# Two-block trunk of attention with pooling, mLSTM and convolutional feed-forward layers

A Trainium2 kernel in Tile, and a series of changes to it. Each change is traced through the code, then its result is given.

The kernel runs four layers over a resident activation `x`: attention with pooling, a feed-forward layer, an mLSTM and a second feed-forward layer. `Stream` loads weight chunks on the sync queue and splits each into a high and a low `F32R` part, and TensorE accumulates three partial products in PSUM. In the attention layer `Weave` interleaves generators with the projections: each `tick` advances a modelled time and traces one step of the first due entry, which fixes the written order. Slots come from rotating tags, among them two each of `pr`, `pt`, `qt`, `q0` and `mm` and four of `ps`; dependencies and slot releases order the engines.

## The inputs

The reference program's inputs, by name, type and shape:

~~~text
x: float32 [1, 256, 2048]
norm_mix: float32 [2, 2048]
norm_ffn: float32 [2, 2048]
w_in_ab: float32 [1, 2048, 3072]
pool_w: float32 [1, 4, 128, 128]
pool_scale: float32 [1, 512]
q_norm: float32 [1, 128]
k_norm: float32 [1, 128]
w_out_ab: float32 [1, 2048, 2048]
w_in_c: float32 [1, 2048, 8224]
b_gate_c: float32 [1, 32]
h_norm_c: float32 [1, 2048]
w_out_c: float32 [1, 2048, 2048]
w_up: float32 [2, 2048, 11264]
conv_w: float32 [2, 3, 11264]
conv_b: float32 [2, 11264]
w_down: float32 [2, 5632, 2048]
~~~

## The kernel

This version passes the check below.

~~~python
from contextlib import ExitStack
import numpy as np
import concourse.bass as bass
import concourse.tile as tile
from concourse import mybir
from concourse._compat import with_exitstack
F32 = mybir.dt.float32
F32R = mybir.dt.float32r
AF = mybir.ActivationFunctionType
ALU = mybir.AluOpType
AX = mybir.AxisListType
PSUM = bass.MemoryType.PSUM
P = 128
D = 2048
S = 256
KT = D // P
GRID_W = 64
THETA = 10000.0
EPS = 1e-6
HD = 128
HEADS = 12
KVH = 4
GROUP = HEADS // KVH
WINDOWS = (2, 4, 8, 16)
MH = 8
MD = 256
DFF = 5632
FT = DFF // P
FCH = [8, 8, 8, 8, 8, 4]
CH = 8
NEG = -1.0e30
ATT_PARTS = [[4 + h for h in range(8)], [0, 1, 2, 3], [4 + h for h in range(8, 12)]]
ML_PARTS = [list(range(12)), list(range(12, 16))]
C_GAIN = 0
C_ID = 64
C_ONE = C_ID + P
C_CONV = C_ONE + P
C_PSC = C_CONV + 2 * 88 * 4
C_HN = C_PSC + 4
NC_ALL = C_HN + 16
A_QN = 0
A_COS = A_QN + 512
A_PW = A_COS + 512
A_INV = A_PW + 512
NC_ATT = A_INV + 1024
M_MSK = 0
M_BG = M_MSK + 512
NC_ML = M_BG + 32
class Stream:
    def __init__(self, nc, wpool, spool, srcs, load_ahead, split_ahead):
        self.nc, self.wpool, self.spool, self.srcs = nc, wpool, spool, srcs
        self.la, self.sa = load_ahead, split_ahead
        self.w, self.hl = {}, {}
        self.n_load = self.n_split = self.at = 0
    def _load(self):
        i = self.n_load
        w = self.wpool.tile([P, CH * P], F32, tag="w", name=f"w{i}")
        self.nc.sync.dma_start(w, self.srcs[i])
        self.w[i] = w
        self.n_load += 1
    def _split(self):
        i = self.n_split
        w = self.w.pop(i)
        hl = self.spool.tile([P, 2, CH * P], F32R, tag="hl", name=f"hl{i}")
        self.nc.scalar.copy(hl[:, 0, :], w)
        self.nc.vector.tensor_sub(hl[:, 1, :], w, hl[:, 0, :].bitcast(F32))
        self.hl[i] = hl
        self.n_split += 1
    def ahead(self, i):
        n = len(self.srcs)
        while self.n_load < min(n, i + self.la + 1):
            if self.n_load >= self.n_split + self.la - self.sa + 1:
                self._split()
            self._load()
        while self.n_split < min(n, i + self.sa + 1):
            self._split()
    def next(self):
        i = self.at
        self.ahead(i)
        self.at += 1
        return self.hl.pop(i)
class Weave:
    def __init__(self):
        self.t, self.q = 0.0, []
    def add(self, gen, delay=0.0):
        e = [self.t + delay, gen]
        self.q.append(e)
        return e
    def _run(self, e):
        try:
            e[0] = self.t + next(e[1])
        except StopIteration:
            self.q.remove(e)
    def tick(self, dt):
        self.t += dt
        for e in self.q:
            if e[0] <= self.t:
                self._run(e)
                break
    def until(self, done):
        while self.q and not done():
            e = min(self.q, key=lambda e: e[0])
            self.t = max(self.t, e[0])
            self._run(e)
@with_exitstack
def trunk(ctx: ExitStack, tc: tile.TileContext, xT, call, catt, cml, wgate, weights, out):
    nc = tc.nc
    v, a, g, pe = nc.vector, nc.scalar, nc.gpsimd, nc.tensor
    def pool(name, bufs, **kw):
        return ctx.enter_context(tc.tile_pool(name=name, bufs=bufs, **kw))
    cp = pool("const", 1)
    xp = pool("xres", 1)
    actp = pool("act", 1)
    wp = pool("wraw", 6)
    sp = pool("wsplit", 4)
    smp = pool("small", 2)
    sm1 = pool("small1", 1)
    mmp = pool("mm", 2, space=PSUM)
    psp = pool("ps", 4, space=PSUM)
    cst = cp.tile([P, NC_ALL], F32, tag="call", name="cst")
    a.dma_start(cst[:, :C_CONV], call[:, :C_CONV])
    x = xp.tile([P, KT, S], F32, tag="x", name="x")
    st = Stream(nc, wp, sp, weights, 5, 2)
    for i in range(4):
        nc.sync.dma_start(x[:, 4 * i : 4 * i + 4, :], xT[:, 4 * i : 4 * i + 4, :])
        st.n_load < 3 and st._load()
    a.dma_start(cst[:, C_CONV:], call[:, C_CONV:])
    wv = Weave()
    ident = cst[:, C_ID : C_ID + P]
    ones = cst[:, C_ONE : C_ONE + P]
    def gain(n, k):
        c = C_GAIN + n * KT + k
        return cst[:, c : c + 1]
    def mm(out_, lhsT, rhs, start, stop):
        pe.matmul(out_, lhsT, rhs, start=start, stop=stop, skip_group_check=True)
    def rsqrt(ss, n, scale, name):
        t = smp.tile([P, n], F32, tag=f"rv{n}", name=f"rv_{name}")
        v.tensor_scalar(t, ss, scale, EPS, ALU.mult, ALU.add)
        y = smp.tile([P, n], F32, tag=f"ry{n}", name=f"ry_{name}")
        g.tensor_tensor(y, t, mhalf[:, :n], ALU.pow)
        e = smp.tile([P, n], F32, tag=f"re{n}", name=f"re_{name}")
        v.tensor_mul(e, y, y)
        v.tensor_mul(e, e, t)
        v.tensor_scalar(e, e, -0.5, 1.5, ALU.mult, ALU.add)
        v.tensor_mul(e, e, y)
        return e
    mhalf = cp.tile([P, 8], F32, tag="mhalf", name="mhalf")
    v.memset(mhalf, -0.5)
    class Norm:
        def __init__(self, n):
            self.n = n
            self.xx = actp.tile([P, KT, 2, S], F32R, tag="A", name=f"xx{n}")
            self.acc = sm1.tile([P, S], F32, tag="acc", name=f"acc{n}")
            self.done = 0
        def add(self, k, cnt):
            n = self.n
            for j in range(k, k + cnt):
                a.activation(self.xx[:, j, 0, :], x[:, j, :], AF.Copy, scale=gain(n, j))
                v.scalar_tensor_tensor(
                    self.xx[:, j, 1, :], x[:, j, :], gain(n, j),
                    self.xx[:, j, 0, :].bitcast(F32), ALU.mult, ALU.subtract)
                if self.done == 0:
                    a.activation(self.acc, x[:, j, :], AF.Square)
                else:
                    sq = smp.tile([P, S], F32, tag="sq", name=f"sq{n}_{j}")
                    a.activation(sq, x[:, j, :], AF.Square)
                    g.tensor_add(self.acc, self.acc, sq)
                self.done += 1
        def finish(self):
            n = self.n
            pt = psp.tile([P, 512], F32, tag="ps", name=f"nps{n}")
            for t in range(2):
                mm(pt[:, t : t + 1], self.acc[:, t * P : t * P + P], ones[:, 0:1], True, True)
            self.rcol = rsqrt(pt[:, 0:2], 2, 1.0 / D, f"n{n}")
            yield 2.5
            dg = smp.tile([P, 2, P], F32, tag="sq", name=f"dg{n}")
            for t in range(2):
                v.tensor_scalar_mul(dg[:, t, :], ident, self.rcol[:, t : t + 1])
            yield 1.0
            pr = psp.tile([P, 512], F32, tag="ps", name=f"npr{n}")
            mm(pr[:, 0:S], ones, dg.rearrange("p a b -> p (a b)"), True, True)
            self.R = sm1.tile([P, S], F32, tag="R", name=f"R{n}")
            v.tensor_copy(self.R, pr[:, 0:S])
        def finish_now(self):
            for _ in self.finish():
                pass
    def stat_group(act, kts, name):
        ps = mmp.tile([P, 2, 2, S], F32, tag="mm", name=name)
        stat_part(ps, act, kts, True, True)
        return ps
    def stat_part(ps, act, kts, first, last):
        n = len(kts)
        hl = None
        for i, k in enumerate(kts):
            if i % 4 == 0:
                hl = st.next()
            src = act(k)
            for m in range(2):
                c = ((i % 4) * 2 + m) * P
                mm(ps[:, m].rearrange("p a b -> p (a b)"), hl[:, 0, c : c + P],
                   src.rearrange("p a b -> p (a b)"), first and i == 0, False)
                mm(ps[:, m, 1, :], hl[:, 1, c : c + P], src[:, 0, :], False, last and i == n - 1)
            wv.tick(0.645)
    def mov_group(act, name):
        ps = mmp.tile([P, 2, 512], F32, tag="mm", name=name)
        hl = None
        for k in range(KT):
            if k % 2 == 0:
                hl = st.next()
            src = act(k)
            c = (k % 2) * 512
            for t in range(2):
                xh, xl = src[:, 0, t * P : t * P + P], src[:, 1, t * P : t * P + P]
                mm(ps[:, t, :], xh, hl[:, 0, c : c + 512], k == 0, False)
                mm(ps[:, t, :], xh, hl[:, 1, c : c + 512], False, False)
                mm(ps[:, t, :], xl, hl[:, 0, c : c + 512], False, k == KT - 1)
            wv.tick(1.29)
        return ps
    def gather(tp, ps, name):
        tb = tp.tile([P, 2, S], F32, tag="tb", name=f"tb_{name}")
        a.copy(tb, ps[:, :, 1, :])
        v.tensor_add(tb, ps[:, :, 0, :], tb)
        return tb
    def bc(ap, n):
        return ap.unsqueeze(1).to_broadcast([ap.shape[0], n, ap.shape[1]])
    def out_proj(cat, norm, tp, name, parts, ready):
        pss = [mmp.tile([P, 2, 2, S], F32, tag="mm", name=f"op{name}_{i}") for i in range(2)]
        for i, kts in enumerate(parts):
            ready(i)
            for ps in pss:
                stat_part(ps, cat, kts, i == 0, i == len(parts) - 1)
        for d2 in range(KT // 2):
            ps = pss[d2] if d2 < 2 else stat_group(cat, sum(parts, []), f"op{name}_{d2}")
            u = gather(tp, ps, f"op{name}_{d2}")
            xs = x[:, 2 * d2 : 2 * d2 + 2, :]
            g.tensor_add(xs, xs, u)
            norm.add(2 * d2, 2)
    def attention_layer(norm, nxt):
        with ExitStack() as es:
            def lp(name, bufs):
                return es.enter_context(tc.tile_pool(name=name, bufs=bufs, reuse_waits="tile"))
            kp, tp, t1p = lp("att_c", 1), lp("att_t", 2), lp("att_1", 1)
            kc = tp.tile([P, A_PW], F32, tag="rot", name="katt")
            a.dma_start(kc, catt[:, :A_PW])
            catb = [actp.tile([P, 8, 2, S], F32R, tag=f"B{i}", name=f"cat{i}") for i in range(2)]
            def cat(k):
                return catb[k // 8][:, k % 8]
            tab = kp.tile([P, 4, 2, P], F32, tag="tab", name="tab")
            for i in range(4):
                gn = kc[:, A_QN + i * P : A_QN + (i + 1) * P]
                tr = kc[:, A_COS + (i % 2) * 2 * P : A_COS + (i % 2 + 1) * 2 * P]
                g.tensor_mul(tab[:, i], tr.rearrange("p (t d) -> p t d", t=2), bc(gn, 2))
            def block(ps, ti, dst, name):
                rot = tp.tile([P, 2, 512], F32, tag="rot", name=f"rot_{name}")
                q0s, t2s = [], []
                for t in range(2):
                    q0 = tp.tile([P, 512], F32, tag="q0", name=f"q0_{name}{t}")
                    a.activation(q0, ps[:, t, :], AF.Copy, scale=norm.rcol[:, t : t + 1])
                    g.tensor_mul(rot[:, t, :].rearrange("p (h d) -> p h d", h=4),
                                 q0.rearrange("p (h d) -> p h d", h=4), bc(tab[:, ti, t], 4))
                    t2 = t1p.tile([P, 512], F32, tag=f"qt2{t}", name=f"qt2_{name}{t}")
                    q4 = q0.rearrange("p (h a b c) -> p h a b c", h=4, a=2, b=2)
                    o4 = t2.rearrange("p (h a b c) -> p h a b c", h=4, a=2, b=2)
                    gs = tab[:, ti + 1, t].rearrange("p (a b c) -> p a b c", a=2, b=2)
                    for b in range(2):
                        gb = gs[:, :, b, :].unsqueeze(1).to_broadcast([P, 4, 2, 32])
                        v.tensor_mul(o4[:, :, :, b, :], q4[:, :, :, 1 - b, :], gb)
                    q0s.append(q0)
                    t2s.append(t2)
                for t in range(2):
                    (g, v)[t].tensor_add(rot[:, t, :], rot[:, t, :], t2s[t])
                for t in range(2):
                    g.tensor_mul(q0s[t], q0s[t], q0s[t])
                yield 2.5
                ss = smp.tile([P, 8], F32, tag="qss", name=f"qss_{name}")
                def scales():
                    for t in range(2):
                        v.tensor_reduce(ss[:, 4 * t : 4 * t + 4], q0s[t].rearrange("p (h d) -> p h d", h=4),
                                        AX.X, ALU.add)
                    return rsqrt(ss, 8, 1.0 / HD, f"q{name}")
                rq = None
                if name == "k":
                    rq = scales()
                    yield 4.0
                    for t in range(2):
                        r4 = rot[:, t, :].rearrange("p (h d) -> p h d", h=4)
                        v.tensor_mul(r4, r4, rq[:, 4 * t : 4 * t + 4].unsqueeze(2).to_broadcast([P, 4, P]))
                    yield 2.5
                for h2 in range(2):
                    tr = psp.tile([P, 2, S], F32, tag="ps", name=f"tr_{name}{h2}")
                    for h in range(2):
                        for t in range(2):
                            c = (2 * h2 + h) * P
                            pe.transpose(tr[:, h, t * P : t * P + P], rot[:, t, c : c + P], ident)
                    d = dst(h2)
                    a.copy(d[:, 0], tr)
                    v.tensor_sub(d[:, 1], tr, d[:, 0].bitcast(F32))
                    if rq is None:
                        rq = scales()
                    yield 0.6
                return rq
            def head(h, qt, hh, kt, vt, rq):
                kv = h // GROUP
                sc = psp.tile([P, 2, S], F32, tag="ps", name=f"sc{h}")
                for t in range(2):
                    q_h = qt[:, 0, hh, t * P : t * P + P]
                    q_l = qt[:, 1, hh, t * P : t * P + P]
                    mm(sc[:, t, :], q_h, kt[:, 0, kv, :], t == 0, False)
                    mm(sc[:, t, :], q_h, kt[:, 1, kv, :], False, False)
                    mm(sc[:, t, :], q_l, kt[:, 0, kv, :], False, t == 1)
                mx = smp.tile([P, 2], F32, tag="mx", name=f"mx{h}")
                v.tensor_reduce(mx, sc, AX.X, ALU.max)
                sl = rq[:, :, h % 4]
                v.scalar_tensor_tensor(mx, mx, -1.0, sl, ALU.mult, ALU.mult)
                pr = tp.tile([P, 2, S], F32, tag="pr", name=f"pr{h}")
                sm = smp.tile([P, 2], F32, tag="sm", name=f"sm{h}")
                for t in range(2):
                    a.activation(pr[:, t, :], sc[:, t, :], AF.Exp, bias=mx[:, t : t + 1], scale=sl[:, t : t + 1],
                                 accum_out=sm[:, t : t + 1])
                v.reciprocal(sm, sm)
                for t in range(2):
                    a.activation(pr[:, t, :], pr[:, t, :], AF.Copy, scale=sm[:, t : t + 1])
                yield 5.0
                tr = psp.tile([P, 2, S], F32, tag="ps", name=f"ptr{h}")
                for s_ in range(2):
                    for t in range(2):
                        pe.transpose(tr[:, s_, t * P : t * P + P], pr[:, t, s_ * P : s_ * P + P], ident)
                pt = tp.tile([P, 2, 2, S], F32R, tag="pt", name=f"pt{h}")
                a.copy(pt[:, 0], tr)
                v.tensor_sub(pt[:, 1], tr, pt[:, 0].bitcast(F32))
                yield 3.5
                while "v" not in done:
                    yield 1.0
                ov = psp.tile([P, 2, S], F32, tag="ps", name=f"ov{h}")
                for s_ in range(2):
                    v_h = vt[:, 0, s_, kv * P : kv * P + P]
                    v_l = vt[:, 1, s_, kv * P : kv * P + P]
                    mm(ov[:, 0, :], v_h, pt[:, 0, s_, :], s_ == 0, False)
                    mm(ov[:, 0, :], v_h, pt[:, 1, s_, :], False, False)
                    mm(ov[:, 0, :], v_l, pt[:, 0, s_, :], False, s_ == 1)
                c = cat(4 + h)
                a.copy(c[:, 0, :], ov[:, 0, :])
                v.tensor_sub(c[:, 1, :], ov[:, 0, :], c[:, 0, :].bitcast(F32))
                done.add(h)
            def xx(k):
                return norm.xx[:, k]
            done = set()
            kt = kp.tile([P, 2, 4, S], F32R, tag="kt", name="kt")
            vt = kp.tile([P, 2, 2, 512], F32R, tag="vt", name="vt")
            def k_block(ps):
                fin = norm.finish()
                yield next(fin)
                yield from block(ps, 2, lambda h2: kt[:, :, 2 * h2 : 2 * h2 + 2, :], "k")
                yield from fin
            def q_block(ps, qb, gap):
                qt = [tp.tile([P, 2, 2, S], F32R, tag="qt", name=f"qt{qb}{i}") for i in range(2)]
                rq = yield from block(ps, 0, lambda h2: qt[h2], f"q{qb}")
                rs = smp.tile([P, 8], F32, tag="rs", name=f"rs{qb}")
                v.tensor_scalar_mul(rs, rq, HD ** -0.5)
                rs = rs.rearrange("p (t h) -> p t h", t=2)
                for hh in range(4):
                    wv.add(head(qb * 4 + hh, qt[hh // 2], hh % 2, kt, vt, rs), 1.0 + gap * hh)
            def pool_group(ps, g2):
                if g2 == 0:
                    pw = tp.tile([P, 4, P], F32, tag="rot", name="pw")
                    a.dma_start(pw.rearrange("p g d -> p (g d)"), catt[:, A_PW : A_PW + 512])
                    inv = tp.tile([P, 4, S], F32, tag="rot", name="inv")
                    a.dma_start(inv.rearrange("p g d -> p (g d)"), catt[:, A_INV:])
                    pool_c.extend((pw, inv))
                pw, inv = pool_c
                u = gather(tp, ps, f"pool{g2}")
                v.tensor_mul(u, u, bc(norm.R, 2))
                yield 0.6
                mss = []
                for j in range(2):
                    gi = 2 * g2 + j
                    w = WINDOWS[gi]
                    eng = (v, g)[gi == 2]
                    pad = tp.tile([P, S + 16], F32, tag="q0", name=f"pad{gi}")
                    g.memset(pad, 0.0)
                    g.tensor_copy(pad[:, 8 : 8 + S], u[:, j, :])
                    n, ln = 1, S + 16
                    cur = pad
                    while n < w:
                        nx = t1p.tile([P, S + 16], F32, tag=("w", f"qt2{j}")[n.bit_length() % 2],
                                      name=f"w{gi}_{n}")
                        ln -= n
                        eng.tensor_add(nx[:, :ln], cur[:, :ln], cur[:, n : n + ln])
                        cur, n = nx, 2 * n
                    o = 8 - w // 2
                    ms = tp.tile([P, S], F32, tag="pr", name=f"ms{gi}")
                    eng.tensor_mul(ms, cur[:, o : o + S], inv[:, gi])
                    eng.tensor_sub(ms, ms, u[:, j, :])
                    mss.append(ms)
                    yield 1.0
                yield 3.0
                py = psp.tile([P, 2, S], F32, tag="ps", name=f"py{g2}")
                for j in range(2):
                    gi = 2 * g2 + j
                    mm(py[:, j, :], pw[:, gi, :], mss[j], True, True)
                    ys = tp.tile([P, S], F32, tag="pr", name=f"ys{gi}")
                    a.activation(ys, py[:, j, :], AF.Copy, scale=cst[:, C_PSC + gi : C_PSC + gi + 1])
                    c = cat(gi)
                    a.copy(c[:, 0, :], ys)
                    v.tensor_sub(c[:, 1, :], ys, c[:, 0, :].bitcast(F32))
                done.add(f"pool{g2}")
            wv.add(k_block(mov_group(xx, "kproj")), 1.0)
            wv.add(q_block(mov_group(xx, "qproj0"), 0, 4.5))
            ps = mov_group(xx, "vproj")
            vf = tp.tile([P, 2, 512], F32, tag="rot", name="vf")
            for t in range(2):
                a.activation(vf[:, t, :], ps[:, t, :], AF.Copy, scale=norm.rcol[:, t : t + 1])
            a.copy(vt[:, 0], vf)
            v.tensor_sub(vt[:, 1], vf, vt[:, 0].bitcast(F32))
            done.add("v")
            for qb in (1, 2):
                wv.add(q_block(mov_group(xx, f"qproj{qb}"), qb, (4.5, 3.5)[qb - 1]))
            pool_c = []
            for g2 in range(2):
                wv.add(pool_group(stat_group(xx, list(range(KT)), f"pool{g2}"), g2))
            need = [set(range(8)), {"pool0", "pool1"}, set(range(8, 12))]
            def ready(i):
                wv.until(lambda: need[i] <= done)
            out_proj(cat, nxt, tp, "0", ATT_PARTS, ready)
    def mlstm_layer(norm, nxt):
        with ExitStack() as es:
            def lp(name, bufs):
                return es.enter_context(tc.tile_pool(name=name, bufs=bufs, reuse_waits="tile"))
            kp, tp, t1p = lp("ml_c", 1), lp("ml_t", 2), lp("ml_1", 1)
            kc = kp.tile([P, NC_ML], F32, tag="kc", name="kml")
            a.dma_start(kc, cml)
            wgf = t1p.tile([P, KT, 32], F32, tag="vf", name="wgf")
            a.dma_start(wgf, wgate)
            wg = t1p.tile([P, KT, 2, 32], F32R, tag="at", name="wg")
            a.copy(wg[:, :, 0, :], wgf)
            v.tensor_sub(wg[:, :, 1, :], wgf, wg[:, :, 0, :].bitcast(F32))
            identr = kp.tile([P, P], F32R, tag="identr", name="identr")
            a.copy(identr, ident)
            catb = [actp.tile([P, 8, 2, S], F32R, tag=f"B{i}", name=f"mcat{i}") for i in range(2)]
            def cat(k):
                return catb[k // 8][:, k % 8]
            def xx(k):
                return norm.xx[:, k]
            def gates():
                ps = psp.tile([P, 2, 2, 32], F32, tag="ps", name="gps")
                for k in range(KT):
                    src = norm.xx[:, k]
                    for t in range(2):
                        xh, xl = src[:, 0, t * P : t * P + P], src[:, 1, t * P : t * P + P]
                        first = k == 0 and t == 0
                        mm(ps[:, t].rearrange("p a b -> p (a b)"), xh,
                           wg[:, k].rearrange("p a b -> p (a b)"), first, False)
                        mm(ps[:, t, 1, :], xl, wg[:, k, 0, :], False, k == KT - 1)
                gb = kp.tile([P, 2, 32], F32, tag="gb", name="gb")
                a.copy(gb, ps[:, :, 1, :])
                v.tensor_add(gb, ps[:, :, 0, :], gb)
                gp = kp.tile([P, 2, 2, 40], F32, tag="gp", name="gp")
                v.memset(gp, 0.0)
                bg = kc[:, M_BG : M_BG + 32].rearrange("p (d i h) -> p d i h", d=2, i=2)
                for t in range(2):
                    g4 = gb[:, t, :].rearrange("p (d i h) -> p d i h", d=2, i=2)
                    for i in range(2):
                        for d in range(2):
                            v.scalar_tensor_tensor(
                                gp[:, t, i, d * 32 : d * 32 + 8], g4[:, d, i, :], norm.rcol[:, t : t + 1],
                                bg[:, d, i, :], ALU.mult, ALU.add)
                rows = psp.tile([P, 2, S], F32, tag="ps", name="rows")
                n = 0
                for i in range(2):
                    for t in range(2):
                        mm(rows[0:40, i, t * P : t * P + P], gp[:, t, i, :], ident, n == 0, n == 3)
                        n += 1
                Q = slice(0, 40)
                ra = t1p.tile([40, 4, S], F32, tag="vf", name="rows_a")
                rb = t1p.tile([40, 4, S], F32, tag="at", name="rows_b")
                la, le, ll, B, gg, M, E, on = (r[:, j, :] for r in (ra, rb) for j in range(4))
                f = rows[Q, 1, :]
                a.activation(la, f, AF.Abs)
                a.activation(le, la, AF.Exp, scale=-1.0)
                a.activation(le, le, AF.Ln, bias=1.0)
                v.scalar_tensor_tensor(ll, f, 0.0, le, ALU.min, ALU.subtract)
                v.memset(on, 1.0)
                v.memset(B, 0.0)
                v.memset(M, 0.0)
                v.tensor_tensor_scan(B[0:8], on[0:8], ll[0:8], 0.0, ALU.mult, ALU.add)
                v.tensor_tensor_scan(B[32:40, ::-1], on[32:40], ll[32:40, ::-1], 0.0, ALU.mult, ALU.add)
                v.tensor_sub(gg, rows[Q, 0, :], B)
                v.tensor_tensor_scan(M[0:8], gg[0:8], gg[0:8], 0.0, ALU.max, ALU.max)
                v.tensor_tensor_scan(M[32:40, ::-1], gg[32:40, ::-1], gg[32:40, ::-1], 0.0, ALU.max, ALU.max)
                v.tensor_add(E, B, M)
                a.activation(E, E, AF.Exp, scale=-1.0)
                gr = kp.tile([40, 2, S], F32R, tag="gr", name="gr")
                a.copy(gr[:, 0], gg)
                v.tensor_sub(gr[:, 1], gg, gr[:, 0].bitcast(F32))
                cols = psp.tile([P, 2, 2, 40], F32, tag="ps", name="cols")
                n = 0
                for j, src in enumerate((M, E)):
                    for t in range(2):
                        mm(cols[:, j, t, :], src[:, t * P : t * P + P], ident[0:40, 0:40], n == 0, n == 3)
                        n += 1
                mc = kp.tile([P, 2, 8, 2, 2], F32, tag="mc", name="mc")
                for j in range(2):
                    for t in range(2):
                        for d in range(2):
                            v.tensor_copy(mc[:, j, :, t, d], cols[:, j, t, d * 32 : d * 32 + 8])
                return gr, mc
            def scaled(ps, name, scale, hl):
                u = gather(tp, ps, name)
                v.scalar_tensor_tensor(u, u, scale, bc(norm.R, 2), ALU.mult, ALU.mult)
                if not hl:
                    return u
                r = tp.tile([P, 2, 2, S], F32R, tag=name[0] + "hl", name=f"hl_{name}")
                a.copy(r[:, 0], u)
                v.tensor_sub(r[:, 1], u, r[:, 0].bitcast(F32))
                return r
            blocks = [(0, 0, 0, P, 0), (0, 1, 0, S, P), (1, 0, 0, S, 3 * P), (1, 1, P, P, 5 * P)]
            low = kc[:, M_MSK + P : M_MSK + 2 * P]
            zlow = kc[:, M_MSK : M_MSK + 2 * P]
            upz = kc[:, M_MSK + 2 * P : M_MSK + 4 * P]
            up = kc[:, M_MSK + 2 * P : M_MSK + 3 * P]
            masks = [low, upz, zlow, up]
            def scores(h, q, kk, gr, mc):
                G = psp.tile([P, 2, S], F32, tag="ps", name=f"G{h}")
                for d in range(2):
                    r = d * 32 + h
                    sel = identr[0:40, r : r + 1].to_broadcast([40, P])
                    mm(G[:, d, :], sel, gr[:, 0], d == 0, False)
                    mm(G[:, d, :], sel, gr[:, 1], False, d == 1)
                arg = t1p.tile([P, 6 * P], F32, tag="arg", name=f"arg{h}")
                for (t, d, c, n, o), mk in zip(blocks, masks):
                    v.scalar_tensor_tensor(arg[:, o : o + n], G[:, d, c : c + n], mc[:, 0, h, t, d : d + 1],
                                           mk, ALU.subtract, ALU.min)
                a.activation(arg, arg, AF.Exp)
                qk = psp.tile([P, 2, S], F32, tag="ps", name=f"qk{h}")
                for t in range(2):
                    for e in range(2):
                        q_h, q_l = (q[:, i, e, t * P : t * P + P] for i in range(2))
                        mm(qk[:, t, :], q_h, kk[:, 0, e, :], t == 0 and e == 0, False)
                        mm(qk[:, t, :], q_h, kk[:, 1, e, :], False, False)
                        mm(qk[:, t, :], q_l, kk[:, 0, e, :], False, t == 1 and e == 1)
                den = smp.tile([P, 4], F32, tag="den", name=f"den{h}")
                for i, (t, d, c, n, o) in enumerate(blocks):
                    v.scalar_tensor_tensor(arg[:, o : o + n], qk[:, t, c : c + n], 1.0, arg[:, o : o + n],
                                           ALU.mult, ALU.mult, accum_out=den[:, i : i + 1])
                r = smp.tile([P, 4], F32, tag="denr", name=f"denr{h}")
                v.scalar_tensor_tensor(r, den, -1.0, den, ALU.mult, ALU.max)
                v.tensor_max(r, r, mc[:, 1, h].rearrange("p t d -> p (t d)"))
                v.reciprocal(r, r)
                A = t1p.tile([P, 2, S], F32, tag="Amat", name=f"A{h}")
                v.tensor_scalar_mul(A[:, 0, :], arg[:, P : 3 * P], r[:, 1:2])
                v.scalar_tensor_tensor(A[:, 0, 0:P], arg[:, 0:P], r[:, 0:1], A[:, 0, 0:P], ALU.mult, ALU.add)
                v.tensor_scalar_mul(A[:, 1, :], arg[:, 3 * P : 5 * P], r[:, 2:3])
                v.scalar_tensor_tensor(A[:, 1, P:S], arg[:, 5 * P : 6 * P], r[:, 3:4], A[:, 1, P:S],
                                       ALU.mult, ALU.add)
                tr = psp.tile([P, 2, S], F32, tag="ps", name=f"atr{h}")
                for s_ in range(2):
                    for t in range(2):
                        pe.transpose(tr[:, s_, t * P : t * P + P], A[:, t, s_ * P : s_ * P + P], ident)
                at = t1p.tile([P, 2, 2, S], F32R, tag="at", name=f"at{h}")
                a.copy(at[:, 0], tr)
                v.tensor_sub(at[:, 1], tr, at[:, 0].bitcast(F32))
                return at
            def values(h, at, vt, hh):
                av = psp.tile([P, 2, MD], F32, tag="ps", name=f"av{h}")
                for t in range(2):
                    for s_ in range(2):
                        a_h, a_l = (at[:, i, s_, t * P : t * P + P] for i in range(2))
                        vh, vl = (vt[:, i, s_, hh * MD : hh * MD + MD] for i in range(2))
                        mm(av[:, t, :], a_h, vh, t == 0 and s_ == 0, False)
                        mm(av[:, t, :], a_h, vl, False, False)
                        mm(av[:, t, :], a_l, vh, False, t == 1 and s_ == 1)
                ss = smp.tile([P, 2], F32, tag="hss", name=f"hss{h}")
                hn = t1p.tile([P, 2, MD], F32, tag="hn", name=f"hn{h}")
                for t in range(2):
                    a.activation(hn[:, t, :], av[:, t, :], AF.Square, accum_out=ss[:, t : t + 1])
                r = rsqrt(ss, 2, 1.0 / MD, f"h{h}")
                for t in range(2):
                    a.activation(hn[:, t, :], av[:, t, :], AF.Copy, scale=r[:, t : t + 1])
                return hn
            def gated(h, hn, og):
                tr = psp.tile([P, 2, S], F32, tag="ps", name=f"htr{h}")
                for e in range(2):
                    for t in range(2):
                        pe.transpose(tr[:, e, t * P : t * P + P], hn[:, t, e * P : e * P + P], ident)
                y = t1p.tile([P, 2, S], F32, tag="y", name=f"y{h}")
                for e in range(2):
                    c = C_HN + 2 * h + e
                    v.scalar_tensor_tensor(y[:, e, :], tr[:, e, :], cst[:, c : c + 1], og[:, e, :],
                                           ALU.mult, ALU.mult)
                dst = catb[h // 4][:, (2 * h) % 8 : (2 * h) % 8 + 2]
                a.copy(dst[:, :, 0, :], y)
                v.tensor_sub(dst[:, :, 1, :], y, dst[:, :, 0, :].bitcast(F32))
            gr = mc = None
            for hp in range(MH // 2):
                ps = mov_group(xx, f"mv{hp}")
                if hp == 0:
                    norm.finish_now()
                vf = t1p.tile([P, 2, 512], F32, tag="vf", name=f"mvf{hp}")
                for t in range(2):
                    a.activation(vf[:, t, :], ps[:, t, :], AF.Copy, scale=norm.rcol[:, t : t + 1])
                vt = t1p.tile([P, 2, 2, 512], F32R, tag="vt", name=f"mvt{hp}")
                a.copy(vt[:, 0], vf)
                v.tensor_sub(vt[:, 1], vf, vt[:, 0].bitcast(F32))
                if hp == 0:
                    gr, mc = gates()
                for hh in range(2):
                    h = 2 * hp + hh
                    q = scaled(stat_group(xx, list(range(KT)), f"mq{h}"), f"q{h}", MD ** -0.5, True)
                    kk = scaled(stat_group(xx, list(range(KT)), f"mk{h}"), f"k{h}", 1.0, True)
                    at = scores(h, q, kk, gr, mc)
                    hn = values(h, at, vt, hh)
                    o = scaled(stat_group(xx, list(range(KT)), f"mo{h}"), f"o{h}", 1.0, False)
                    og = t1p.tile([P, 2, S], F32, tag="og", name=f"og{h}")
                    a.activation(og, o, AF.Exp, scale=-1.0)
                    g.tensor_scalar_add(og, og, 1.0)
                    v.reciprocal(og, og)
                    gated(h, hn, og)
            out_proj(cat, nxt, tp, "1", ML_PARTS, lambda i: None)
    def ffn_layer(layer, norm, nxt):
        with ExitStack() as es:
            def lp(name, bufs):
                return es.enter_context(tc.tile_pool(name=name, bufs=bufs, reuse_waits="tile"))
            tp = lp(f"ff{layer}", 2)
            def cw(tl, j):
                c = C_CONV + layer * 88 * 4 + tl * 4 + j
                return cst[:, c : c + 1]
            def xx(k):
                return norm.xx[:, k]
            def up(f, gt, i):
                ps = stat_group(xx, list(range(KT)), f"up{layer}_{f}")
                if f == 0:
                    norm.finish_now()
                u = gather(tp, ps, f"up{layer}_{f}")
                g.tensor_mul(u, u, bc(norm.R, 2))
                y = tp.tile([P, 2, S], F32, tag="y", name=f"y{layer}_{f}")
                for j in range(2):
                    tl = f + j * FT
                    a.activation(y[:, j, :], u[:, j, :], AF.Identity, scale=cw(tl, 1), bias=cw(tl, 3))
                    v.scalar_tensor_tensor(y[:, j, 1:S], u[:, j, 0 : S - 1], cw(tl, 0), y[:, j, 1:S],
                                           ALU.mult, ALU.add)
                    v.scalar_tensor_tensor(y[:, j, 0 : S - 1], u[:, j, 1:S], cw(tl, 2), y[:, j, 0 : S - 1],
                                           ALU.mult, ALU.add)
                s_ = tp.tile([P, S], F32, tag="silu", name=f"s{layer}_{f}")
                a.activation(s_, y[:, 0, :], AF.Silu)
                v.tensor_mul(s_, s_, y[:, 1, :])
                a.copy(gt[:, i, 0, :], s_)
                v.tensor_sub(gt[:, i, 1, :], s_, gt[:, i, 0, :].bitcast(F32))
            def down_evac(u, d0, last):
                xs = x[:, d0 : d0 + 2, :]
                if last and nxt is None:
                    v.tensor_add(xs, xs, u)
                    nc.sync.dma_start(out[:, d0 : d0 + 2, :], xs)
                    return
                g.tensor_add(xs, xs, u)
                if last:
                    nxt.add(d0, 2)
            def down(c, gt, last):
                for d2 in range(KT // 2):
                    ps = stat_group(lambda k: gt[:, k], list(range(FCH[c])), f"dn{layer}_{c}_{d2}")
                    down_evac(gather(tp, ps, f"dn{layer}_{c}_{d2}"), 2 * d2, last)
            f, gts = 0, []
            for c, n in enumerate(FCH):
                gt = actp.tile([P, 8, 2, S], F32R, tag=f"B{c % 2}", name=f"g{layer}_{c}")
                gts.append(gt)
                for i in range(n):
                    up(f, gt, i)
                    f += 1
                if c:
                    down(c - 1, gts[c - 1], False)
            down(len(FCH) - 1, gts[-1], True)
    norms = [Norm(0)]
    norms[0].add(0, KT)
    norms.append(Norm(1))
    attention_layer(norms[0], norms[1])
    norms.append(Norm(2))
    ffn_layer(0, norms[1], norms[2])
    norms.append(Norm(3))
    mlstm_layer(norms[2], norms[3])
    ffn_layer(1, norms[3], None)
def _stat(w, kts):
    k = len(kts)
    t = w.reshape(k, P, 2, P)[:, :, :, :]
    return t.reshape(k // 4, 4, P, 2, P).transpose(0, 2, 1, 3, 4).reshape(k // 4, P, CH * P)
def _mov(w):
    return w.reshape(KT // 2, 2, P, 512).transpose(0, 2, 1, 3).reshape(KT // 2, P, CH * P)
def _out_chunks(w, parts):
    t = w.reshape(KT, P, D)
    def some(kts, c):
        return _stat(t[kts][:, :, c : c + 256].reshape(len(kts) * P, 256), kts)
    out = [some(kts, c) for kts in parts for c in (0, 256)]
    return np.concatenate(out + [some(sum(parts, []), c) for c in range(512, D, 256)])
def _att_chunks(w_in, w_out):
    pool_w, q_w = 512, HEADS * HD
    cols = [pool_w + q_w, pool_w, pool_w + q_w + 512, pool_w + 512, pool_w + 1024]
    a = [_mov(w_in[:, c : c + 512]) for c in cols]
    a += [_stat(w_in[:, c : c + 256], range(KT)) for c in (0, 256)]
    return np.concatenate(a), _out_chunks(w_out, ATT_PARTS)
def _ml_chunks(w_in, w_out):
    a = []
    for hp in range(MH // 2):
        a.append(_mov(w_in[:, 2 * D + hp * 512 : 2 * D + hp * 512 + 512]))
        for h in (2 * hp, 2 * hp + 1):
            for part in (0, 1, 3):
                c = part * D + h * MD
                a.append(_stat(w_in[:, c : c + 256], range(KT)))
    return np.concatenate(a), _out_chunks(w_out, ML_PARTS)
def _up_chunks(w):
    t = w.reshape(KT // 4, 4, P, 2, FT, P)
    return np.ascontiguousarray(t.transpose(4, 0, 2, 1, 3, 5)).reshape(FT * (KT // 4), P, CH * P)
def _down_chunks(w):
    out, k0 = [], 0
    for n in FCH:
        rows = w[k0 * P : (k0 + n) * P]
        out += [_stat(rows[:, c : c + 256], range(n)) for c in range(0, D, 256)]
        k0 += n
    return np.concatenate(out)
def _ffn_order():
    seq, u, d = [], 0, 0
    for c, n in enumerate(FCH):
        seq += [("u", u + i) for i in range(4 * n)]
        u += 4 * n
        if c:
            m = FCH[c - 1] // 4 * 8
            seq += [("d", d + i) for i in range(m)]
            d += m
    m = FCH[-1] // 4 * 8
    seq += [("d", d + i) for i in range(m)]
    return seq
def _constants():
    rows = S // GRID_W
    row = np.repeat(np.arange(rows), GRID_W).astype(np.float32)
    col = np.tile(np.arange(GRID_W), rows).astype(np.float32)
    half = HD // 2
    inv = (1.0 / (np.float32(THETA) ** (np.arange(0, half, 2, dtype=np.float32) / np.float32(half)))).astype(np.float32)
    ar, ac = row[:, None] * inv[None, :], col[:, None] * inv[None, :]
    ang = np.concatenate([ar, ar, ac, ac], axis=-1).astype(np.float32)
    cos, sin = np.cos(ang), np.sin(ang)
    sign = np.tile(np.repeat(np.array([-1.0, 1.0], np.float32), 32), 2)
    sin = sin * sign[None, :]
    cs = np.stack([cos.reshape(2, P, HD), sin.reshape(2, P, HD)])
    cs = cs.transpose(2, 0, 1, 3).reshape(P, 512).astype(np.float32)
    t = np.arange(S)
    cnt = np.stack([np.clip(t + w // 2, 0, S) - np.clip(t - w // 2, 0, S) for w in WINDOWS])
    invc = np.broadcast_to((np.float32(1.0) / cnt.astype(np.float32)).reshape(1, -1), (P, 4 * S))
    i = np.arange(P)
    low = np.where(i[None, :] <= i[:, None], 0.0, NEG).astype(np.float32)
    up = np.where(i[None, :] >= i[:, None], 0.0, NEG).astype(np.float32)
    z = np.zeros((P, P), np.float32)
    masks = np.concatenate([z, low, up, z], axis=1)
    return cs, invc, masks
def kernel(**inputs):
    import concourse.bacc as _bacc
    from concourse.bass_utils import run_bass_kernel_spmd as _run
    f32 = np.float32
    i = {k: np.ascontiguousarray(val) for k, val in inputs.items()}
    cs, invc, masks = _constants()
    def per_part(vec):
        return vec.reshape(-1, P).T
    gains = np.concatenate(
        [per_part(i[n][l]) for l in range(2) for n in ("norm_mix", "norm_ffn")], axis=1)
    conv = []
    for l in range(2):
        parts = [per_part(i["conv_w"][l, j]) for j in range(3)] + [per_part(i["conv_b"][l])]
        conv.append(np.stack(parts, axis=2).reshape(P, 88 * 4))
    call = np.concatenate(
        [gains, np.eye(P, dtype=f32), np.ones((P, P), f32)] + conv
        + [per_part(i["pool_scale"][0]), per_part(i["h_norm_c"][0])], axis=1)
    assert call.shape[1] == NC_ALL
    def rolled(vec):
        return vec.reshape(2, 2, 32)[:, ::-1].reshape(HD)
    def rep(vec):
        return np.broadcast_to(vec.reshape(1, -1), (P, vec.size))
    qn, kn = i["q_norm"][0], i["k_norm"][0]
    catt = np.concatenate(
        [rep(qn), rep(rolled(qn)), rep(kn), rep(rolled(kn)), cs,
         i["pool_w"][0].transpose(1, 0, 2).reshape(P, 512), invc], axis=1)
    assert catt.shape[1] == NC_ATT
    cml = np.concatenate([masks, rep(i["b_gate_c"][0])], axis=1)
    wgate = i["w_in_c"][0][:, 4 * D :].reshape(KT, P, 32).transpose(1, 0, 2)
    a_in, a_out = _att_chunks(i["w_in_ab"][0], i["w_out_ab"][0])
    m_in, m_out = _ml_chunks(i["w_in_c"][0], i["w_out_c"][0])
    arrays = {
        "xT": i["x"][0].T.reshape(KT, P, S).transpose(1, 0, 2),
        "call": call, "catt": catt, "cml": cml, "wgate": wgate,
        "a_in": a_in, "a_out": a_out, "m_in": m_in, "m_out": m_out,
    }
    for l in range(2):
        arrays[f"up{l}"] = _up_chunks(i["w_up"][l])
        arrays[f"dn{l}"] = _down_chunks(i["w_down"][l])
    arrays = {k: np.ascontiguousarray(val) for k, val in arrays.items()}
    nc = _bacc.Bacc("TRN2", target_bir_lowering=False, num_devices=1)
    t = {k: nc.dram_tensor(f"in_{k}", val.shape, F32, kind="ExternalInput").ap() for k, val in arrays.items()}
    o = nc.dram_tensor("out", (P, KT, S), F32, kind="ExternalOutput").ap()
    def chunks(name):
        return [t[name][j] for j in range(arrays[name].shape[0])]
    def ffn(l):
        u, d = chunks(f"up{l}"), chunks(f"dn{l}")
        return [(u if w == "u" else d)[j] for w, j in _ffn_order()]
    weights = chunks("a_in") + chunks("a_out") + ffn(0) + chunks("m_in") + chunks("m_out") + ffn(1)
    with tile.TileContext(nc, schedule_with_timeline_sim=True) as tc:
        trunk(tc, t["xT"], t["call"], t["catt"], t["cml"], t["wgate"], weights, o)
    r = _run(nc, [{f"in_{k}": val for k, val in arrays.items()}], core_ids=[0])
    y = r.results[0]["out"]
    return np.ascontiguousarray(y.transpose(1, 0, 2).reshape(D, S).T).reshape(1, S, D)
~~~

## The check

Each version is built for the chip and then run in the instruction-level simulator with its race detector on. The run must end, and the outputs must be finite and agree with the reference within bounds. A version can fail by a data race (a PSUM bank conflict among them), a semaphore race, a deadlock, NaN or inf, wrong values, a read of memory that it has not written, or a refusal by the build. The simulator fills memory that was never written with NaN and refuses most reads of bytes that still belong to an earlier tile. Tile gives a tile its slot at its first write; tiles of one tag take their slots in the order in which the code first writes them, while other ready work may be reordered; a deadlock over slots is found when the kernel is built.

## Change 1, to the kernel above

~~~diff
--- before.py
+++ after.py
@@ -271,7 +271,7 @@
                     (g, v)[t].tensor_add(rot[:, t, :], rot[:, t, :], t2s[t])
                 for t in range(2):
                     g.tensor_mul(q0s[t], q0s[t], q0s[t])
-                yield 2.5
+                yield 4.0
                 ss = smp.tile([P, 8], F32, tag="qss", name=f"qss_{name}")
                 def scales():
                     for t in range(2):
@@ -405,7 +405,7 @@
                     v.tensor_sub(c[:, 1, :], ys, c[:, 0, :].bitcast(F32))
                 done.add(f"pool{g2}")
             wv.add(k_block(mov_group(xx, "kproj")), 1.0)
-            wv.add(q_block(mov_group(xx, "qproj0"), 0, 4.5))
+            wv.add(q_block(mov_group(xx, "qproj0"), 0, 5.5))
             ps = mov_group(xx, "vproj")
             vf = tp.tile([P, 2, 512], F32, tag="rot", name="vf")
             for t in range(2):
@@ -414,7 +414,7 @@
             v.tensor_sub(vt[:, 1], vf, vt[:, 0].bitcast(F32))
             done.add("v")
             for qb in (1, 2):
-                wv.add(q_block(mov_group(xx, f"qproj{qb}"), qb, (4.5, 3.5)[qb - 1]))
+                wv.add(q_block(mov_group(xx, f"qproj{qb}"), qb, (5.5, 4.5)[qb - 1]))
             pool_c = []
             for g2 in range(2):
                 wv.add(pool_group(stat_group(xx, list(range(KT)), f"pool{g2}"), g2))
~~~

This change lengthens the yield in `block` that precedes the sums of squares and transposes, and widens the gaps between heads of all three `q_block` calls. Two things are to be checked: whether the `pr` tiles of the last heads and of `pool_group` can always get slots without waiting on each other, and whether each `qt` tile has been read by both its heads before a later `q_block` needs its slot.

When `pool_group` 0 is added, `wv.t` is 5 × 16 × 1.29 + 16 × 0.645 = 113.52. The steps trace `ptr7` at 114.81, `ms0` at 115.455, `ms1` at 116.745, `pr9` at 117.39, `ptr8` at 119.325, `py0` with `ys0` and `ys1` at 121.26, `ptr9` at 122.55. On two `pr` slots, `ms0` follows `pr7` through `ptr7`, `ms1` follows `pr8` through `ptr8`, `pr9` follows `ms0` through the first `py0` matmul, and `ys0` follows `pr9` through `ptr9`.

In `ps` order `ptr9` stands behind `py0` and `sc10`, and `ov7` and `ptr8` vacate slots. PE order is free, so `ptr9` may pass the second `py0` matmul. Later, `pr11` follows `pr10` through `ptr10`, and `ms3` follows `pr11` through `ptr11`, traced before `py1`. No circle closes.

`qt10` and `qt11` are first written at 89.01 and 90.30, after the scores of heads 0 to 3, the last at 69.66. `qt20` comes at 110.295, after heads 4 and 5 (92.88, 99.33). `qt21` comes at 110.94, after heads 6 and 7 (103.845, 109.65).

Verdict: it passes the check.

Result: the version passed the check.

## Change 2, to the kernel above

~~~diff
--- before.py
+++ after.py
@@ -271,7 +271,7 @@
                     (g, v)[t].tensor_add(rot[:, t, :], rot[:, t, :], t2s[t])
                 for t in range(2):
                     g.tensor_mul(q0s[t], q0s[t], q0s[t])
-                yield 2.5
+                yield 1.2
                 ss = smp.tile([P, 8], F32, tag="qss", name=f"qss_{name}")
                 def scales():
                     for t in range(2):
@@ -405,7 +405,7 @@
                     v.tensor_sub(c[:, 1, :], ys, c[:, 0, :].bitcast(F32))
                 done.add(f"pool{g2}")
             wv.add(k_block(mov_group(xx, "kproj")), 1.0)
-            wv.add(q_block(mov_group(xx, "qproj0"), 0, 4.5))
+            wv.add(q_block(mov_group(xx, "qproj0"), 0, 5.0))
             ps = mov_group(xx, "vproj")
             vf = tp.tile([P, 2, 512], F32, tag="rot", name="vf")
             for t in range(2):
@@ -414,7 +414,7 @@
             v.tensor_sub(vt[:, 1], vf, vt[:, 0].bitcast(F32))
             done.add("v")
             for qb in (1, 2):
-                wv.add(q_block(mov_group(xx, f"qproj{qb}"), qb, (4.5, 3.5)[qb - 1]))
+                wv.add(q_block(mov_group(xx, f"qproj{qb}"), qb, (5.0, 2.5)[qb - 1]))
             pool_c = []
             for g2 in range(2):
                 wv.add(pool_group(stat_group(xx, list(range(KT)), f"pool{g2}"), g2))
~~~

This change shortens the yield in `block` before the sums of squares, widens the head gap of the first two `q_block` calls and narrows that of the third. Two things are to be checked: whether heads 8 to 11 and `pool_group` can share the two `pr` slots without a circular wait, and whether `pt` tiles written before `vt` leave every `ov` matmul able to run.

Heads 8 to 11 are added with delays 2.5 apart. The steps trace `pr8` at 110.295, `pr9` at 112.23, `pr10` at 114.81, `ptr8` at 115.455, `ms0` at 116.10, `ptr9` at 117.39, `pr11` at 118.035, `ms1` at 118.68, `ptr10` at 119.97, `ptr11` at 123.195 and `py0` at 124.485. On two slots, `pr10` follows `pr8` through `ptr8`, `ms0` follows `pr9` through `ptr9`, `pr11` follows `pr10` through `ptr10`, `ms1` follows `pr11` through `ptr11`, and `ys0` follows `ms0` through the first `py0` matmul.

Some transposes are written after the tile that waits, but PE order is free and each reads, beside `ident`, only a tile earlier in this chain. Of four `ps` slots at most two hold scores awaiting a `pr` slot, so the transposes get theirs. No circle closes.

Head 0 writes `pt0` at 52.89. First in `q`, it then takes every tick from 56.76 to 61.92 in `while "v" not in done:`, so head 1's step, due at 59.18, stays untraced. One of two `pt` slots is used before `vt`, whose matmuls read no `pt`. `ov0` follows at 63.21, `pt1` at 64.50.

Verdict: it passes the check.

Result: the version passed the check.

## Change 3, on top of change 1

~~~diff
--- before.py
+++ after.py
@@ -271,7 +271,7 @@
                     (g, v)[t].tensor_add(rot[:, t, :], rot[:, t, :], t2s[t])
                 for t in range(2):
                     g.tensor_mul(q0s[t], q0s[t], q0s[t])
-                yield 4.0
+                yield 1.2
                 ss = smp.tile([P, 8], F32, tag="qss", name=f"qss_{name}")
                 def scales():
                     for t in range(2):
@@ -404,6 +404,7 @@
                     a.copy(c[:, 0, :], ys)
                     v.tensor_sub(c[:, 1, :], ys, c[:, 0, :].bitcast(F32))
                 done.add(f"pool{g2}")
+            ms_ = es.enter_context(tc.manual_schedule(engines={mybir.EngineType.PE}))
             wv.add(k_block(mov_group(xx, "kproj")), 1.0)
             wv.add(q_block(mov_group(xx, "qproj0"), 0, 5.5))
             ps = mov_group(xx, "vproj")
~~~

This change shortens the yield in `block` to 1.2 and fixes the PE instruction order from the first projection with `tc.manual_schedule`. Two things are to be checked: whether heads that reach `pt` before `vproj` is evacuated need no slot freed only by PE work behind their own, and whether `pr` tiles of `head` and `pool_group` get slots without waiting on a later PE instruction.

Head 0 writes `pt0` at 52.89, during `vproj`. It is first in `q` and takes each tick from 56.76 to 61.92 with `yield 1.0`, so head 1's second step, due at 59.18, is not traced before `done.add("v")`. `pt0` uses one of two empty slots, and the remaining `vproj` matmuls read no `pt` and stand before `ov0`. This place holds.

Later the steps trace `ms0` at 116.10, `ms1` at 117.39, `ptr9` at 118.68, `pr10` at 119.325, `pr11` at 123.195, `py0` with `ys0` at 123.84, and `ptr10` at 124.485. Of two `pr` slots, `ptr8` vacates one for `ms0` and `ptr9` one for `ms1`; the first `py0` matmul passes that of `ms0` to `pr10`. `pr11` then faces `ms1` and `pr10`.

`ms1` is freed by the second `py0` matmul, which shares one 2048-byte bank with the read that fills `ys0` and is kept behind it; `ys0` is first written only after `pr11`. `pr10` is freed by `ptr10`, which the fixed PE order puts behind that same matmul. Both releases wait on `pr11`, so the circle is closed.

Verdict: it deadlocks.

Result: the version deadlocked.

~~~text
DeadlockException: Deadlock detected!
Tile pr11_1666 (needed by I-1668, InstActivation from kernel.py::318) is waiting for a slot of tag 'pr' of pool 'att_t' (bufs=2); all of that tag's slots are held by ms1_1564, pr10_1611.
Tile hl52_1789 (needed by I-1790, InstTensorCopy from kernel.py::65) is waiting for a slot of tag 'hl' of pool 'wsplit' (bufs=4); all of that tag's slots are held by hl48_1594, hl49_1632, hl50_1692, hl51_1737.
Tile w58_1870 (needed by I-1871, InstDMACopy from kernel.py::58) is waiting for a slot of tag 'w' of pool 'wraw' (bufs=6); all of that tag's slots are held by w52_1630, w53_1690, w54_1735, w55_1787, w56_1808, w57_1849.
If the tiles on a line above must be live at the same time, raise bufs= for their tag or give some of them another tag.
[cut]
~~~

## Change 4, on top of change 1

This one passes the check and is taken as given; a later change starts from it.

~~~diff
--- before.py
+++ after.py
@@ -388,7 +388,7 @@
                         eng.tensor_add(nx[:, :ln], cur[:, :ln], cur[:, n : n + ln])
                         cur, n = nx, 2 * n
                     o = 8 - w // 2
-                    ms = tp.tile([P, S], F32, tag="pr", name=f"ms{gi}")
+                    ms = pad[:, :S]
                     eng.tensor_mul(ms, cur[:, o : o + S], inv[:, gi])
                     eng.tensor_sub(ms, ms, u[:, j, :])
                     mss.append(ms)
@@ -398,7 +398,7 @@
                 for j in range(2):
                     gi = 2 * g2 + j
                     mm(py[:, j, :], pw[:, gi, :], mss[j], True, True)
-                    ys = tp.tile([P, S], F32, tag="pr", name=f"ys{gi}")
+                    ys = mss[j]
                     a.activation(ys, py[:, j, :], AF.Copy, scale=cst[:, C_PSC + gi : C_PSC + gi + 1])
                     c = cat(gi)
                     a.copy(c[:, 0, :], ys)
@@ -797,7 +797,7 @@
         u, d = chunks(f"up{l}"), chunks(f"dn{l}")
         return [(u if w == "u" else d)[j] for w, j in _ffn_order()]
     weights = chunks("a_in") + chunks("a_out") + ffn(0) + chunks("m_in") + chunks("m_out") + ffn(1)
-    with tile.TileContext(nc, schedule_with_timeline_sim=True) as tc:
+    with tile.TileContext(nc, linearize=True) as tc:
         trunk(tc, t["xT"], t["call"], t["catt"], t["cml"], t["wgate"], weights, o)
     r = _run(nc, [{f"in_{k}": val for k, val in arrays.items()}], core_ids=[0])
     y = r.results[0]["out"]
~~~

## Change 5, on top of change 1

~~~diff
--- before.py
+++ after.py
@@ -82,10 +82,15 @@
 class Weave:
     def __init__(self):
         self.t, self.q = 0.0, []
+        self.free = {"pr": 2, "pt": 2, "qt": 2}
     def add(self, gen, delay=0.0):
         e = [self.t + delay, gen]
         self.q.append(e)
         return e
+    def take(self, tag):
+        while not self.free[tag]:
+            yield 0.3
+        self.free[tag] -= 1
     def _run(self, e):
         try:
             e[0] = self.t + next(e[1])
@@ -287,6 +292,8 @@
                         v.tensor_mul(r4, r4, rq[:, 4 * t : 4 * t + 4].unsqueeze(2).to_broadcast([P, 4, P]))
                     yield 2.5
                 for h2 in range(2):
+                    if name != "k":
+                        yield from wv.take("qt")
                     tr = psp.tile([P, 2, S], F32, tag="ps", name=f"tr_{name}{h2}")
                     for h in range(2):
                         for t in range(2):
@@ -300,6 +307,7 @@
                     yield 0.6
                 return rq
             def head(h, qt, hh, kt, vt, rq):
+                yield from wv.take("pr")
                 kv = h // GROUP
                 sc = psp.tile([P, 2, S], F32, tag="ps", name=f"sc{h}")
                 for t in range(2):
@@ -320,7 +328,11 @@
                 v.reciprocal(sm, sm)
                 for t in range(2):
                     a.activation(pr[:, t, :], pr[:, t, :], AF.Copy, scale=sm[:, t : t + 1])
+                if h % 2:
+                    wv.free["qt"] += 1
                 yield 5.0
+                yield from wv.take("pt")
+                wv.free["pr"] += 1
                 tr = psp.tile([P, 2, S], F32, tag="ps", name=f"ptr{h}")
                 for s_ in range(2):
                     for t in range(2):
@@ -331,6 +343,7 @@
                 yield 3.5
                 while "v" not in done:
                     yield 1.0
+                wv.free["pt"] += 1
                 ov = psp.tile([P, 2, S], F32, tag="ps", name=f"ov{h}")
                 for s_ in range(2):
                     v_h = vt[:, 0, s_, kv * P : kv * P + P]
@@ -353,8 +366,11 @@
                 yield from block(ps, 2, lambda h2: kt[:, :, 2 * h2 : 2 * h2 + 2, :], "k")
                 yield from fin
             def q_block(ps, qb, gap):
-                qt = [tp.tile([P, 2, 2, S], F32R, tag="qt", name=f"qt{qb}{i}") for i in range(2)]
-                rq = yield from block(ps, 0, lambda h2: qt[h2], f"q{qb}")
+                qt = []
+                def dst(i):
+                    qt.append(tp.tile([P, 2, 2, S], F32R, tag="qt", name=f"qt{qb}{i}"))
+                    return qt[i]
+                rq = yield from block(ps, 0, dst, f"q{qb}")
                 rs = smp.tile([P, 8], F32, tag="rs", name=f"rs{qb}")
                 v.tensor_scalar_mul(rs, rq, HD ** -0.5)
                 rs = rs.rearrange("p (t h) -> p t h", t=2)
@@ -404,6 +420,7 @@
                     a.copy(c[:, 0, :], ys)
                     v.tensor_sub(c[:, 1, :], ys, c[:, 0, :].bitcast(F32))
                 done.add(f"pool{g2}")
+            ms_ = es.enter_context(tc.manual_schedule(engines={mybir.EngineType.PE}))
             wv.add(k_block(mov_group(xx, "kproj")), 1.0)
             wv.add(q_block(mov_group(xx, "qproj0"), 0, 5.5))
             ps = mov_group(xx, "vproj")
~~~

This change makes `head` and `block` claim `pr`, `pt` and `qt` slots through `Weave.take`, creates `qt` tiles on demand, and fixes the PE order with `tc.manual_schedule`. Two things are to be checked: whether `wv.free["qt"]` is raised only after both heads reading that tile are traced, and whether the `pr` tiles of `pool_group`, which call no `take`, get slots without waiting on later PE work.

In `head`, `if h % 2:` raises `wv.free["qt"]` after the odd head's score matmuls are traced. `qt[hh // 2]` serves heads 2i and 2i + 1, and the even head is added first and due first. A blocked `take` returns after 0.3, less than any tick, and `tick` runs the first due entry, so the even head is traced first. Scores 6 and 7 come at 103.845 and 109.65, the claim for `qt21` at 110.94. This place holds.

`ms` and `ys` use tag `pr` but never touch `free["pr"]`. The steps trace `ms0` at 115.455, `ms1` at 116.745, then head 9, whose `take` finds a count of 1, writes `pr9` at 117.39. `py0` comes at 121.26, `ptr9` at 122.55. `ptr7` and `ptr8` vacate slots for `ms0` and `ms1`, and the first `py0` matmul passes the slot of `ms0` to `pr9`.

`ys0` then needs `ms1` or `pr9` released. The second `py0` matmul, which reads `ms1`, shares a 2048-byte bank with the activation filling `ys0` and follows it. `ptr9`, which reads `pr9`, stands behind that matmul in the fixed PE order. Each waits on the next, and nothing on PE advances.

Verdict: it deadlocks.

Result: the version deadlocked.

~~~text
DeadlockException: Deadlock detected!
Tile ys0_1598 (needed by I-1599, InstActivation from kernel.py::418) is waiting for a slot of tag 'pr' of pool 'att_t' (bufs=2); all of that tag's slots are held by ms1_1526, pr9_1543.
Tile hl51_1712 (needed by I-1713, InstTensorCopy from kernel.py::65) is waiting for a slot of tag 'hl' of pool 'wsplit' (bufs=4); all of that tag's slots are held by hl47_1512, hl48_1569, hl49_1609, hl50_1666.
Tile w57_1840 (needed by I-1841, InstDMACopy from kernel.py::58) is waiting for a slot of tag 'w' of pool 'wraw' (bufs=6); all of that tag's slots are held by w51_1567, w52_1607, w53_1664, w54_1710, w55_1770, w56_1800.
If the tiles on a line above must be live at the same time, raise bufs= for their tag or give some of them another tag.
[cut]
~~~

## Change 6, on top of change 1

~~~diff
--- before.py
+++ after.py
@@ -271,7 +271,7 @@
                     (g, v)[t].tensor_add(rot[:, t, :], rot[:, t, :], t2s[t])
                 for t in range(2):
                     g.tensor_mul(q0s[t], q0s[t], q0s[t])
-                yield 4.0
+                yield 2.5
                 ss = smp.tile([P, 8], F32, tag="qss", name=f"qss_{name}")
                 def scales():
                     for t in range(2):
@@ -328,7 +328,7 @@
                 pt = tp.tile([P, 2, 2, S], F32R, tag="pt", name=f"pt{h}")
                 a.copy(pt[:, 0], tr)
                 v.tensor_sub(pt[:, 1], tr, pt[:, 0].bitcast(F32))
-                yield 3.5
+                yield 2.5
                 while "v" not in done:
                     yield 1.0
                 ov = psp.tile([P, 2, S], F32, tag="ps", name=f"ov{h}")
@@ -414,7 +414,7 @@
             v.tensor_sub(vt[:, 1], vf, vt[:, 0].bitcast(F32))
             done.add("v")
             for qb in (1, 2):
-                wv.add(q_block(mov_group(xx, f"qproj{qb}"), qb, (5.5, 4.5)[qb - 1]))
+                wv.add(q_block(mov_group(xx, f"qproj{qb}"), qb, (4.5, 3.0)[qb - 1]))
             pool_c = []
             for g2 in range(2):
                 wv.add(pool_group(stat_group(xx, list(range(KT)), f"pool{g2}"), g2))
~~~

This change shortens the yields before the sums of squares in `block` and before the `ov` matmuls in `head`, and narrows the gaps of the last two `q_block` calls. Two things are to be checked: whether each `qt` tile's slot is free of unread scores when a later `q_block` writes it, and whether heads 8 to 11 and `pool_group` can share the two `pr` slots without a circular wait.

`qt10` and `qt11` are first written at 86.43 and 87.72, after the scores of heads 0 to 3, the last at 68.37. `qt20` comes at 108.36, after scores 4 and 5 (90.30, 96.75), and `qt21` at 109.65, after scores 6 and 7 (99.33, 103.845). Both readers of each old tile are traced before its slot passes on.

The `pr` order is `pr8`, `pr9`, `ms0`, `ms1`, `pr10`, `pr11`, `ys0`, `ys1`. `ms0` follows `pr8` through `ptr8`, `ms1` follows `pr9` through `ptr9`, `pr10` follows `ms0` through the first `py0` matmul, `pr11` follows `pr10` through `ptr10`, and `ys0` follows `pr11` through `ptr11`.

In `ps` order, `py0` (121.905) stands before `ptr10` (123.84) and `ptr11` (127.065), so the first `py0` matmul waits for neither. `sc10` and `sc11` hold two of four slots; `ov8` and `ptr9` vacate the others for `py0` and `ov9`. After `pr10` is written, `sc10` leaves too. PE order is free, so both transposes may pass the second `py0` matmul, which follows `ys0` in its bank. The chain runs out without a circle.

Verdict: it passes the check.

Result: the version passed the check.

## Change 7, on top of change 4

~~~diff
--- before.py
+++ after.py
@@ -82,10 +82,15 @@
 class Weave:
     def __init__(self):
         self.t, self.q = 0.0, []
+        self.free = {"pr": 2, "pt": 2, "qt": 2}
     def add(self, gen, delay=0.0):
         e = [self.t + delay, gen]
         self.q.append(e)
         return e
+    def take(self, tag):
+        while not self.free[tag]:
+            yield 0.3
+        self.free[tag] -= 1
     def _run(self, e):
         try:
             e[0] = self.t + next(e[1])
@@ -287,6 +292,8 @@
                         v.tensor_mul(r4, r4, rq[:, 4 * t : 4 * t + 4].unsqueeze(2).to_broadcast([P, 4, P]))
                     yield 2.5
                 for h2 in range(2):
+                    if name != "k":
+                        yield from wv.take("qt")
                     tr = psp.tile([P, 2, S], F32, tag="ps", name=f"tr_{name}{h2}")
                     for h in range(2):
                         for t in range(2):
@@ -300,6 +307,7 @@
                     yield 0.6
                 return rq
             def head(h, qt, hh, kt, vt, rq):
+                yield from wv.take("pr")
                 kv = h // GROUP
                 sc = psp.tile([P, 2, S], F32, tag="ps", name=f"sc{h}")
                 for t in range(2):
@@ -320,7 +328,11 @@
                 v.reciprocal(sm, sm)
                 for t in range(2):
                     a.activation(pr[:, t, :], pr[:, t, :], AF.Copy, scale=sm[:, t : t + 1])
+                if h % 2:
+                    wv.free["qt"] += 1
                 yield 5.0
+                yield from wv.take("pt")
+                wv.free["pr"] += 1
                 tr = psp.tile([P, 2, S], F32, tag="ps", name=f"ptr{h}")
                 for s_ in range(2):
                     for t in range(2):
@@ -331,6 +343,7 @@
                 yield 3.5
                 while "v" not in done:
                     yield 1.0
+                wv.free["pt"] += 1
                 ov = psp.tile([P, 2, S], F32, tag="ps", name=f"ov{h}")
                 for s_ in range(2):
                     v_h = vt[:, 0, s_, kv * P : kv * P + P]
@@ -353,8 +366,11 @@
                 yield from block(ps, 2, lambda h2: kt[:, :, 2 * h2 : 2 * h2 + 2, :], "k")
                 yield from fin
             def q_block(ps, qb, gap):
-                qt = [tp.tile([P, 2, 2, S], F32R, tag="qt", name=f"qt{qb}{i}") for i in range(2)]
-                rq = yield from block(ps, 0, lambda h2: qt[h2], f"q{qb}")
+                qt = []
+                def dst(i):
+                    qt.append(tp.tile([P, 2, 2, S], F32R, tag="qt", name=f"qt{qb}{i}"))
+                    return qt[i]
+                rq = yield from block(ps, 0, dst, f"q{qb}")
                 rs = smp.tile([P, 8], F32, tag="rs", name=f"rs{qb}")
                 v.tensor_scalar_mul(rs, rq, HD ** -0.5)
                 rs = rs.rearrange("p (t h) -> p t h", t=2)
@@ -404,6 +420,7 @@
                     a.copy(c[:, 0, :], ys)
                     v.tensor_sub(c[:, 1, :], ys, c[:, 0, :].bitcast(F32))
                 done.add(f"pool{g2}")
+            ms_ = es.enter_context(tc.manual_schedule(engines={mybir.EngineType.PE}))
             wv.add(k_block(mov_group(xx, "kproj")), 1.0)
             wv.add(q_block(mov_group(xx, "qproj0"), 0, 5.5))
             ps = mov_group(xx, "vproj")
@@ -797,7 +814,7 @@
         u, d = chunks(f"up{l}"), chunks(f"dn{l}")
         return [(u if w == "u" else d)[j] for w, j in _ffn_order()]
     weights = chunks("a_in") + chunks("a_out") + ffn(0) + chunks("m_in") + chunks("m_out") + ffn(1)
-    with tile.TileContext(nc, linearize=True) as tc:
+    with tile.TileContext(nc, schedule_with_timeline_sim=True) as tc:
         trunk(tc, t["xT"], t["call"], t["catt"], t["cml"], t["wgate"], weights, o)
     r = _run(nc, [{f"in_{k}": val for k, val in arrays.items()}], core_ids=[0])
     y = r.results[0]["out"]
~~~

This change adds `Weave.take` claims for `pr`, `pt` and `qt`, creates `qt` tiles on demand, fixes the PE order, and returns to `schedule_with_timeline_sim=True`. Two things are to be checked: whether the `free` counts match every tile of those tags, each returned only once its last reads are traced or follow without a yield, and whether `pad`, serving as `ms` and `ys`, gets its `q0` slot without waiting on later PE work.

`self.free` starts at 2 for each tag, matching `tp` with two buffers. Here only `head` writes `pr` and `pt`, and only `q_block` writes `qt`. `wv.free["pr"] += 1` is followed without a yield by the transposes that read `pr`, and `wv.free["pt"] += 1` by the `ov` matmuls. `qt` is returned by the odd head after both heads' scores are traced. Thus every claimed slot is released by PE work already written: `pr9` at 117.39 follows `ptr7` at 114.81, and `pr10` at 121.905 follows `ptr8` at 119.325.

The `q0` tiles of the last `block` are read last by `v.tensor_reduce` at 110.295. `pad0` is first written at 115.455 and `pad1` at 116.745, one slot each. The loop runs at least once, so `cur` is another tile when `ms` overwrites `pad`.

At 121.26 the first `py0` matmul reads `ms0`, and the activation then writes `ys` over it with no new slot. The second matmul follows in the same bank. `pad2` comes at 125.13, after every reader of `pad0`. No `pad` waits for later PE work.

Verdict: it passes the check.

Result: the version passed the check.
